# A change to a kernel

A Trainium2 kernel in Tile for eight cores. Each change is traced through the code before it is run; then its result is given, and at the end why.

## The inputs

From the reference program:

~~~python
D_MODEL = 1024
BATCH = 1
SEQ = 256
DEPTH = 1
DEC_BATCH = 1
DEC_SEQ = 2048
PAST_LEN = 128
D_MIX = D_MODEL
N_MIXERS = 4
D_BRANCH = D_MIX // N_MIXERS
N_GROUPS = 4
D_GROUP = D_BRANCH // N_GROUPS
POOL_WINDOWS = (2, 4, 8, 16)
CHUNK = 128
GRID_W = 64
NA_KH_MAX = 8
NA_KW = 16
N_IN_SLICES = 11
D_IN = N_IN_SLICES * D_BRANCH
RMS_EPS = 1e-6
LN_EPS = 1e-5
kernel_name = "hybrid_parallel_group_encoder"
_first_inputs = setup_float32
_narrow_inputs = setup_float32
_drawn_inputs = setup_float32
def setup_float32(seed: int = 0) -> dict:
    key = jax.random.key(0)
    ks = jax.random.split(key, 17)
    f32 = jnp.float32
    n = lambda k, s: jax.random.normal(k, s, f32)
    return {
        "x_prompt": n(ks[0], (BATCH, SEQ, D_MODEL)),
        "x_sample": n(ks[1], (DEC_BATCH, DEC_SEQ, D_MODEL)),
        "c_prompt": n(ks[2], (BATCH, D_MODEL)),
        "c_sample": n(ks[3], (DEC_BATCH, D_MODEL)),
        "norm_g": 1.0 + 0.02 * n(ks[4], (DEPTH, D_MODEL)),
        "w_ada": n(ks[5], (DEPTH, D_MODEL, 3 * D_MODEL)) * (0.5 * D_MODEL ** -0.5),
        "b_ada": 0.02 * n(ks[6], (DEPTH, 3 * D_MODEL)),
        "w_in": n(ks[7], (DEPTH, D_MODEL, D_IN)) * D_MODEL ** -0.5,
        "w_out": n(ks[8], (DEPTH, D_MIX, D_MODEL)) * D_MIX ** -0.5,
        "pool_w": n(ks[9], (DEPTH, N_GROUPS, D_GROUP, D_GROUP)) * D_GROUP ** -0.5,
        "pool_scale": 1.0 + 0.02 * n(ks[10], (DEPTH, D_BRANCH)),
        "sgu_norm_g": 1.0 + 0.02 * n(ks[11], (DEPTH, D_BRANCH)),
        "sgu_w": n(ks[12], (DEPTH, N_GROUPS, CHUNK, CHUNK)) * CHUNK ** -0.5,
        "sgu_b": 1.0 + 0.02 * n(ks[13], (DEPTH, N_GROUPS, CHUNK)),
        "fnet_w": n(ks[14], (DEPTH, N_GROUPS, D_GROUP, D_GROUP)) * D_GROUP ** -0.5,
        "na_rpb": 0.1 * n(ks[15], (DEPTH, N_GROUPS, 2 * NA_KH_MAX - 1, 2 * NA_KW - 1)),
        "final_norm_g": 1.0 + 0.02 * n(ks[16], (D_MODEL,)),
    }
def setup_float32(seed=0):
    import zlib
    import numpy as np
    out = dict(_first_inputs(seed))
    spreads = {}
    factors = {'norm_g': 8.0,
     'b_ada': 4.513,
     'pool_scale': 8.0,
     'sgu_norm_g': 8.0,
     'sgu_b': 8.0,
     'na_rpb': 8.0,
     'final_norm_g': 2.864}
    for name, (base, spread) in spreads.items():
        noise = np.random.default_rng([zlib.crc32(name.encode()), seed]).standard_normal(out[name].shape)
        drawn = base * np.exp(spread * noise) if base else spread * noise
        out[name] = __import__('jax').numpy.asarray(drawn.astype(out[name].dtype))
    for name, factor in factors.items():
        out[name] = (out[name] * factor).astype(out[name].dtype)
    return out
def setup_float32(seed=0):
    out = dict(_narrow_inputs(seed))
    wider = {'pool_scale': 4.62,
     'sgu_norm_g': 6.08,
     'sgu_b': 6.27,
     'na_rpb': 7.51,
     'final_norm_g': 3.37}
    for name, times in wider.items():
        mean = out[name].mean()
        out[name] = (mean + times * (out[name] - mean)).astype(out[name].dtype)
    return out
def setup_float32(seed=0):
    import zlib
    import numpy as np
    out = dict(_drawn_inputs(seed))
    spreads = {}
    factors = {}
    for name, (base, spread) in spreads.items():
        noise = np.random.default_rng([zlib.crc32(name.encode()), seed]).standard_normal(out[name].shape)
        drawn = base * np.exp(spread * noise) if base else spread * noise
        out[name] = __import__('jax').numpy.asarray(drawn.astype(out[name].dtype))
    for name, factor in factors.items():
        out[name] = (out[name] * factor).astype(out[name].dtype)
    return out
def setup_inputs():
    return {k: jnp.asarray(v).astype(jnp.bfloat16) for k, v in setup_float32(0).items()}
~~~

## The kernel

This version passes the check below. Parts that the changes do not touch are left out, as marked.

~~~python
import numpy as np
import ml_dtypes
from concourse import mybir
import concourse.bass as bass
from concourse.libnrt import PhysicalAddress, get_dma_mask_from_physical, logical_to_physical_core_id
BF = mybir.dt.bfloat16
F32 = mybir.dt.float32
AF = mybir.ActivationFunctionType
ALU = mybir.AluOpType
AX = ("core_a", "core_b", "hbm")
G8 = [list(range(8))]
NEG = -1.0e30
# ... lines 13 to 15 left out
    return np.ascontiguousarray(np.asarray(a, dtype=np.float64).astype(np.float32)).astype(ml_dtypes.bfloat16)
def _tables():
# ... lines 18 to 20 left out
    lt = np.arange(8)[None, :, None]
    l = lt * 128 + p
    par, m = np.meshgrid(np.arange(2), np.arange(128), indexing="ij")
    ct = np.zeros((8, 128, 8, 2, 256))
# ... lines 25 to 50 left out
    for i in range(8):
        for g, w in enumerate((2, 4, 8, 16)):
            for L, n, o in ((2048, 256, 0), (256, 32, 256)):
                tt = n * i + np.arange(n)
                lo = np.clip(tt - w // 2, 0, L)
                hi = np.clip(tt - w // 2 + w, 0, L)
                ic[i, 64 * (g % 2):64 * (g % 2) + 64, g // 2, o:o + n] = 1.0 / (hi - lo)
    cm = np.zeros((128, 2, 40))
    for half in range(2):
        cc = 32 * half + 31 - np.arange(32)
# ... lines 61 to 64 left out
        cm[:, half] = np.tile(mm[:, (0 if half == 0 else 24):(40 if half == 0 else 64)], (4, 1))
# ... lines 66 to 73 left out
def kernel(tc, ins, outs):
    nc = tc.nc
    T = {k: nc.inline_tensor(v, name="tab_" + k) for k, v in _tables().items()}
    pid = nc.partition_id()
    POOLE = [mybir.EngineType.Pool]
    def popc(m):
        return bin(m).count("1")
    def phys(arm, rank):
# ... lines 82 to 91 stand in the diff
                   for s in range(8) for e in plan(s) if e[0] == r)
    import contextlib
    es = contextlib.ExitStack()
    with es:
        es.enter_context(tc.manual_schedule())
        sb = es.enter_context(tc.sbuf_pool(name="sb", bufs=1))
        wk = es.enter_context(tc.sbuf_pool(name="wk", bufs=2))
        ps = es.enter_context(tc.psum_pool(name="ps", bufs=8))
        def S(name, shape, dt=BF):
            return sb.tile(shape, dt, name=name)
        def P(shape, dt=F32, name="pb"):
            return ps.tile(shape, dt, name=name, tag="bank")
        xe = S("xe", [128, 2, 8, 256])
        wada = xe[:].rearrange("p a b c -> p (a b c)")[:, 0:3072].rearrange("p (k c) -> p k c", k=8)
        cvec = S("cvec", [128, 2, 8])
# ... lines 107 to 119 stand in the diff
        nc.gpsimd.dma_start(out=xt[48:56, 2, :], in_=ins["x_sample"][0, bass.ds((pid * 256 + 2040) % 2048, 8), :])
# ... lines 121 to 143 stand in the diff
        cmask = blob[:, 36:116].rearrange("p (h c) -> p h c", h=2)
        cs64 = blob[:, 116:372].rearrange("p (f c) -> p f c", f=2)
        icnt = blob[:, 372:948].rearrange("p (a c) -> p a c", a=2)
        dftp = blob[:, 948:1076].rearrange("p (l f c) -> p l f c", l=2, f=2)
# ... lines 148 to 150 left out
        for h in range(4):
            src = scr[0:1, 0:1]
            src = bass.AP(tensor=src.tensor, offset=src.offset + 64 - 24 + 465 * h, ap=[[1, 32], [31, 15], [1, 48]])
            nc.sync.dma_start(out=rtab[32 * h:32 * h + 32], in_=src)
        mhalf = S("mhalf", [128, 1], F32)
# ... lines 156 to 171 stand in the diff
        csil = S("csil", [128, 2, 8])
        nc.vector.scalar_tensor_tensor(out=csil[:], in0=cth[:], scalar=1.0, in1=cvec[:], op0=ALU.add, op1=ALU.mult)
        nc.vector.tensor_scalar(out=csil[:], in0=csil[:], scalar1=0.5, scalar2=None, op0=ALU.mult)
        mps = P([128, 3, 2])
        for t in range(3):
            for k in range(8):
# ... lines 178 to 219 stand in the diff
        nc.vector.scalar_tensor_tensor(out=amul[:], in0=modv[:, 8:16, :], scalar=1.0,
                                       in1=cols[:, 0:8].rearrange("p (k o) -> p k o", o=1).broadcast_to([128, 8, 2]),
# ... lines 222 to 234 stand in the diff
        bias = S("bias", [128, 4, 2, 8, 40])
        for a in range(4):
            nc.gpsimd.tensor_copy(out=bias[:, a], in_=btab[:, :, 3:11, :])
        nc.gpsimd.tensor_copy(out=pbias[:, :, bass.ds((pid % 2) * 24, 40)], in_=btab[:, bass.ds(pid % 2, 1), bass.ds(7 - pid // 2, 4), :].rearrange("p o r c -> p (o r) c"))
        def proj_ch(s, ct, n=288):
            p_ = P([128, 512])
            for k in range(8):
                nc.tensor.matmul(p_[:, 0:n], win[s][:, k, ct * 128:(ct + 1) * 128], hT[:, k, 0:n], start=(k == 0), stop=(k == 7))
            return p_
        def proj_tok(s, t):
            p_ = P([128, 512])
            for k in range(8):
                nc.tensor.matmul(p_[:, 0:256], hT[:, k, t * 128:t * 128 + 128], win[s][:, k, :], start=(k == 0), stop=(k == 7))
            return p_
        prm = P([128, 3, 2, 32])
        def proj_prm(i, s):
# ... lines 251 to 351 stand in the diff
                if hi <= lo:
                    continue
                v = bias[:, a, :, lo:hi, :]
# ... lines 355 to 363 stand in the diff
                nc.tensor.matmul(gps[:, k * 128:(k + 1) * 128], gb[:, 4 * hf + k, 0:1].broadcast_to([128, 128]), ident[:], start=True, stop=True)
            nc.scalar.copy(out=gB[:, hf * 512:(hf + 1) * 512], in_=gps[:])
        for ct in range(2):
            p_ = proj_ch(D_Q, ct)
            for hh in range(2):
                sl = slice(64 * hh, 64 * hh + 64)
                src = p_[sl, 0:288].rearrange("p (t q) -> p t q", q=32)[:, :, ::-1]
                if hh:
# ... lines 372 to 387 stand in the diff
            p_ = proj_ch(A_IN, ct, 320)
            nc.scalar.copy(out=abuf[:, ct, 8:264], in_=p_[:, 0:256])
            nc.scalar.copy(out=abufp[:, ct, 8:40], in_=p_[:, 256:288])
            nc.vector.tensor_tensor(out=abufp[:, ct, 0:8], in0=p_[:, 288:296], in1=hmask[:, 0:8], op=ALU.mult)
# ... lines 392 to 397 stand in the diff
            W = n + 16
            s2 = wk.tile([128, 2, 272], BF, name="s2")
            s4 = wk.tile([128, 2, 272], BF, name="s4")
            s8 = wk.tile([128, 272], BF, name="s8")
# ... lines 402 to 412 left out
        yT = S("yT", [128, 8, 288])
# ... lines 414 to 418 left out
        def f_gate(s, nm, ct):
            p_ = proj_ch(s, ct)
            def fin_():
                th = wk.tile([128, 288], BF, name="th")
                nc.scalar.activation(out=th[:], in_=p_[:, 0:288], func=AF.Tanh, scale=0.5)
                nc.vector.scalar_tensor_tensor(out=sg[nm][:, ct, :], in0=th[:], scalar=1.0, in1=p_[:, 0:288], op0=ALU.add, op1=ALU.mult)
                if nm == "b" and ct == 1:
                    nc.vector.tensor_tensor(out=u[:], in0=u[:], in1=sg["b"][:], op=ALU.mult)
# ... lines 427 to 434 stand in the diff
            if tiles[j] is None:
# ... lines 436 to 449 stand in the diff
            sc = wk.tile([128, 320], F32, name="sc")
            nm_ = wk.tile([128, 1], F32, name="nm_")
            fl = lambda ap: ap.rearrange("p r c -> p (r c)")
# ... lines 453 to 457 left out
            nc.vector.tensor_scalar(out=dg[:], in0=ident[:], scalar1=sm[:], scalar2=None, op0=ALU.mult)
            st_[j] = dg
        def att_tr(j):
# ... lines 461 to 470 stand in the diff
            pts = wk.tile([128, 4, 128], BF, name="pts")
            (nc.scalar.copy if j % 2 else nc.vector.tensor_copy)(out=pts[:, 0:nb], in_=pt[:, 0:nb])
            st_[j] = pts
        def att_pv(j):
            pts = st_[j]
            if tiles[j] is None:
# ... lines 477 to 483 stand in the diff
                return
            a, half = tiles[j]
            if half == 0:
                opst[a] = P([128, 2, 2, 64])
            ops = opst[a]
            vv = vE if a % 2 == 0 else vO
            for ct in range(2):
                for b in range(4):
                    nc.tensor.matmul(ops[:, ct, half, :], vv[:, a // 2 + b, ct * 128:(ct + 1) * 128], pts[:, b, ct * 64:ct * 64 + 64], start=(b == 0), stop=(b == 3))
            if half == 1:
# ... lines 494 to 555 stand in the diff
            nc.vector.scalar_tensor_tensor(out=yT[:, ct, :], in0=p_[:, 0:288], scalar=pscale[:, ct:ct + 1], in1=sg["a"][:, ct, :], op0=ALU.mult, op1=ALU.mult)
        for ct in range(2):
            p_ = P([128, 512])
            for f in range(2):
# ... lines 560 to 567 stand in the diff
            fs = wk.tile([128, 4], F32, name="fs")
            for c in range(2):
                nc.scalar.activation(out=junk[0:n, c * 512:(c + 1) * 512], in_=halves[c], func=AF.Square, accum_out=fs[0:n, c:c + 1])
# ... lines 571 to 582 left out
        nc.vector.tensor_tensor(out=rp[:], in0=po[:], in1=gb[:, :, 1:2].broadcast_to([128, 8, 32]), op=ALU.mult)
        nc.vector.tensor_tensor(out=rpb[:], in0=rp[:], in1=xpT[:], op=ALU.add)
        pot = P([32, 8, 128], BF)
# ... lines 586 to 591 stand in the diff
            for c in range(2):
                cs = slice(c * 512, (c + 1) * 512)
                p_ = P([128, 512])
# ... lines 595 to 598 left out
        with tc.collective(replica_groups=G8, shared_outs=gl, sems=3) as cc:
            for i in range(3):
# ... lines 601 to 604 left out
                for arm in tc.SwitchCoreId(POOLE, n=128):
                    r = arm.logical % 8
                    if i == 0:
                        send(cc, arm, 0, finp[32 * (r % 4):32 * (r % 4) + 32, r // 4, :], fo[2][0:32, :], cc.sems[0])
                    elif r:
                        send(cc, arm, 0, fin[i - 1][:, r, :], fo[i - 1], cc.sems[i])
            for i in range(3):
                for arm in tc.SwitchCoreId(POOLE, n=128):
                    if arm.logical % 8 == 0:
                        inc = sum(popc(get_dma_mask_from_physical(phys(arm, s_).phys, arm.pa.phys)) for s_ in range(0 if i == 0 else 1, 8))
                        cc.wait_inc(cc.sems[i], inc, acquire=[gl[i]])
# ... lines 616 to 620 left out
~~~

## The check

Each version is built for the chip and then run in the instruction-level simulator with its race detector on. The run must end, and the outputs must be finite and agree with the reference within bounds. A version can fail by a data race, a semaphore race, a deadlock, NaN or inf, wrong values, a read of memory that it has not written, or a refusal by the build. The simulator fills memory that was never written with NaN and refuses most reads of bytes that still belong to an earlier tile. Tile gives a tile its slot at its first write; tiles of one tag take their slots in the order in which the code first writes them, while other ready work may be reordered; a deadlock over slots is found when the kernel is built.

## Change 1, to the kernel above

~~~diff
--- before.py
+++ after.py
@@ -82,10 +82,11 @@
         base = arm.logical - arm.logical % 8
         return PhysicalAddress.from_phys(
             logical_to_physical_core_id(base + rank, arm.pa.node_id, trn_type="TRN2"), arm.pa.node_id)
-    def send(cc, arm, d, dst, src, sem):
+    def send(cc, arm, d, dst, src, sem, local=None):
         t = phys(arm, d)
-        cc.remote_dma(dst, src, remote_sem=sem, pid=t.pnc, routing_id=t.rid,
-                      dma_engine_mask=get_dma_mask_from_physical(arm.pa.phys, t.phys))
+        m = get_dma_mask_from_physical(arm.pa.phys, t.phys)
+        cc.remote_dma(dst, src, remote_sem=sem, pid=t.pnc, routing_id=t.rid, dma_engine_mask=m, local_sem=local)
+        return popc(m)
     def expect(arm, plan):
         r = arm.logical % 8
         return sum(popc(get_dma_mask_from_physical(phys(arm, s).phys, arm.pa.phys))
@@ -107,13 +108,12 @@
         xt = S("xt", [128, 3, 1024])
         bada = S("bada", [1, 384])
         wsrc = ins["w_ada"][0].rearrange("(p k) c -> p k c", k=8)
-        nc.sync.dma_start(out=wada[:, 0:4], in_=wsrc[:, 0:4])
         nc.scalar.dma_start(out=cvec[:, 0, :], in_=ins["c_sample"][0].rearrange("(p k) -> p k", k=8))
         nc.scalar.dma_start(out=cvec[:, 1, :], in_=ins["c_prompt"][0].rearrange("(p k) -> p k", k=8))
+        nc.sync.dma_start(out=wada[:, 0:4], in_=wsrc[:, 0:4])
+        nc.sync.dma_start(out=xt[:, 0, :], in_=ins["x_sample"][0, bass.ds(pid * 256, 128), :])
         nc.sync.dma_start(out=wada[:, 4:8], in_=wsrc[:, 4:8])
-        nc.scalar.dma_start(out=xt[:, 0, :], in_=ins["x_sample"][0, bass.ds(pid * 256, 128), :])
-        nc.scalar.dma_start(out=xt[:, 1, :], in_=ins["x_sample"][0, bass.ds(pid * 256 + 128, 128), :])
-        nc.sync.dma_start(out=bada[:], in_=ins["b_ada"][:, :])
+        nc.sync.dma_start(out=xt[:, 1, :], in_=ins["x_sample"][0, bass.ds(pid * 256 + 128, 128), :])
         nc.gpsimd.dma_start(out=xt[0:32, 2, :], in_=ins["x_prompt"][0, bass.ds(pid * 32, 32), :])
         nc.gpsimd.dma_start(out=xt[32:40, 2, :], in_=ins["x_prompt"][0, bass.ds((pid * 32 + 248) % 256, 8), :])
         nc.gpsimd.dma_start(out=xt[40:48, 2, :], in_=ins["x_prompt"][0, bass.ds((pid * 32 + 32) % 256, 8), :])
@@ -121,23 +121,24 @@
         nc.gpsimd.dma_start(out=xt[56:64, 2, :], in_=ins["x_sample"][0, bass.ds((pid * 256 + 256) % 2048, 8), :])
         ident = S("ident", [128, 128])
         nc.sync.dma_start(out=ident[:], in_=T["ident"][:, :])
+        nc.sync.dma_start(out=bada[:], in_=ins["b_ada"][:, :])
         rows = S("rows", [12, 128])
         nc.sync.dma_start(out=rows[0:8], in_=ins["norm_g"][0].rearrange("(k p) -> k p", p=128))
+        winb = S("winb", [128, 4, 8, 256])
+        A_IN, A_G, B_U, B_V, B_G, C_IN, C_G, D_Q, D_K, D_V, D_G = range(11)
+        ORDER = (D_K, D_V, C_IN, B_V, D_Q, A_IN, B_U, D_G, B_G, A_G, C_G)
+        win = {s: winb[:, i % 4] for i, s in enumerate(ORDER)}
+        def load_win(s):
+            nc.sync.dma_start(out=win[s], in_=ins["w_in"][0][:, s * 256:(s + 1) * 256].rearrange("(k p) c -> p k c", p=128))
+        load_win(D_K)
         nc.sync.dma_start(out=rows[8:10], in_=ins["pool_scale"][0].rearrange("(k p) -> k p", p=128))
         nc.sync.dma_start(out=rows[10:12], in_=ins["sgu_norm_g"][0].rearrange("(k p) -> k p", p=128))
-        winb = S("winb", [128, 6, 8, 256])
-        A_IN, A_G, B_U, B_V, B_G, C_IN, C_G, D_Q, D_K, D_V, D_G = range(11)
-        ORDER = (C_IN, B_V, D_V, D_K, D_Q, A_IN, B_U, B_G, D_G, A_G, C_G)
-        win = {s: winb[:, i % 6] for i, s in enumerate(ORDER)}
-        def load_win(s):
-            nc.sync.dma_start(out=win[s], in_=ins["w_in"][0][:, s * 256:(s + 1) * 256].rearrange("(k p) c -> p k c", p=128))
-        load_win(C_IN)
         scr = nc.dram_tensor("rpb_scr", [1, 2048], BF)
         zz = S("zz", [1, 128])
-        nc.gpsimd.memset(zz[:], 0.0)
-        nc.sync.dma_start(out=scr[0:1, 64:1924], in_=ins["na_rpb"].rearrange("o h a b -> o (h a b)"))
-        nc.sync.dma_start(out=scr[0:1, 0:64], in_=zz[0:1, 0:64])
-        nc.sync.dma_start(out=scr[0:1, 1924:2048], in_=zz[0:1, 0:124])
+        nc.vector.memset(zz[:], 0.0)
+        nc.gpsimd.dma_start(out=scr[0:1, 64:1924], in_=ins["na_rpb"].rearrange("o h a b -> o (h a b)"))
+        pad = scr[0:1, 0:1]
+        nc.gpsimd.dma_start(out=bass.AP(tensor=pad.tensor, offset=pad.offset, ap=[[2048, 1], [1924, 2], [1, 64]]), in_=zz[0:1, :].rearrange("o (a b) -> o a b", a=2))
         blob = S("blob", [128, 1076])
         nc.sync.dma_start(out=blob[:], in_=T["blob"][bass.ds(pid, 1)].rearrange("o p c -> (o p) c"))
         hmask = blob[:, 0:32]
@@ -156,16 +157,18 @@
         nc.vector.memset(mhalf[:], -0.5)
         ones = S("ones", [1, 2])
         nc.vector.memset(ones[:], 1.0)
+        dmy = S("dmy", [1, 2])
+        nc.scalar.activation(out=dmy[:], in_=ones[:], func=AF.Gelu_apprx_tanh)
         bdw = S("bdw", [128, 2, 2, 128])
-        nc.gpsimd.memset(bdw[:], 0.0)
+        nc.vector.memset(bdw[:], 0.0)
         qbd = S("qbd", [128, 2, 9, 4, 32])
-        nc.gpsimd.memset(qbd[:], 0.0)
+        nc.vector.memset(qbd[:], 0.0)
         pbias = S("pbias", [128, 4, 64])
-        nc.gpsimd.memset(pbias[:], NEG)
+        nc.vector.memset(pbias[:], NEG)
         pbufs = []
         for i in range(4):
             pb = S("pb%d" % i, [128, 8, 64])
-            nc.gpsimd.memset(pb[:], 0.0)
+            nc.vector.memset(pb[:], 0.0)
             pbufs.append(pb)
         cth = S("cth", [128, 2, 8])
         nc.scalar.activation(out=cth[:], in_=cvec[:], func=AF.Tanh, scale=0.5)
@@ -178,42 +181,74 @@
                 nc.tensor.matmul(mps[:, t, :], wada[:, k, t * 128:(t + 1) * 128], csil[:, :, k], start=(k == 0), stop=False)
             nc.tensor.matmul(mps[:, t, :], bada[0:1, t * 128:(t + 1) * 128], ones[:], start=False, stop=True)
         mod_s = S("mod_s", [128, 3, 2], F32)
-        nc.vector.tensor_copy(out=mod_s[:], in_=mps[:])
         junk = S("junk", [128, 1024])
+        junk2 = S("junk2", [128, 1024])
         ssq = S("ssq", [128, 3], F32)
         rstd = S("rstd", [128, 3], F32)
         xn = S("xn", [128, 3, 1024])
-        hraw = S("hraw", [128, 8, 320])
-        xpT = S("xpT", [128, 8, 32])
+        NTOK = (128, 128, 64)
+        nc.scalar.activation(out=junk[:], in_=xt[:, 0], func=AF.Square, accum_out=ssq[:, 0:1])
+        nc.vector.tensor_tensor_reduce(out=junk2[:], in0=xt[:, 1], in1=xt[:, 1], scale=1.0, scalar=0.0, op0=ALU.mult, op1=ALU.add, accum_out=ssq[:, 1:2])
+        nc.scalar.activation(out=junk[0:64], in_=xt[0:64, 2], func=AF.Square, accum_out=ssq[0:64, 2:3])
         for t in range(3):
-            n = 128 if t < 2 else 64
-            nc.scalar.activation(out=junk[0:n], in_=xt[0:n, t], func=AF.Square, accum_out=ssq[0:n, t:t + 1])
+            n = NTOK[t]
             nc.vector.tensor_scalar(out=rstd[0:n, t:t + 1], in0=ssq[0:n, t:t + 1], scalar1=1.0 / 1024, scalar2=1e-6, op0=ALU.mult, op1=ALU.add)
             nc.gpsimd.tensor_tensor(out=rstd[0:n, t:t + 1], in0=rstd[0:n, t:t + 1], in1=mhalf[0:n], op=ALU.pow)
+        nc.vector.tensor_copy(out=mod_s[:], in_=mps[:])
+        modl = S("modl", [128, 8, 6], F32)
+        landx = S("landx", [128, 8, 512])
+        vE = S("vE", [128, 6, 256])
+        kT = [S("kT%d" % ct, [128, 12, 64]) for ct in range(2)]
+        landkp = S("landkp", [128, 8, 64])
+        landpp = S("landpp", [128, 2, 768])
+        kp = S("kp", [128, 2, 32])
+        gx = S("gx", [128, 2, 256])
+        pp = S("pp", [32, 3, 256])
+        halo = [ap for tl in (kT[0], kT[1]) for ap in (tl[:, 0:4, :], tl[:, 8:12, :])] + [vE[:, 0:2, :], vE[:, 4:6, :]]
+        def plan_m(r):
+            return [((r + j) % 8, modl[:, r, :], mod_s[:].rearrange("p t i -> p (t i)")) for j in range(8)]
+        def plan_kv(r):
+            out = []
+            for d in range(8):
+                prv = d - 1 if d else 1
+                nxt = d + 1 if d < 7 else 6
+                for src_rank, s0 in ((prv, 0), (nxt, 8)):
+                    if src_rank == r:
+                        for ct in range(2):
+                            out.append((d, kT[ct][:, s0:s0 + 4, :], kT[ct][:, 4:8, :]))
+                        out.append((d, vE[:, s0 // 2:s0 // 2 + 2, :], vE[:, 2:4, :]))
+            for j in range(8):
+                out.append(((r + j) % 8, landkp[:, r, :], kp[:].rearrange("p a b -> p (a b)")))
+            return out
+        def plan_x(r):
+            return [((r + j) % 8, landx[:, r, :], gx[:].rearrange("p t c -> p (t c)")) for j in range(8)]
+        def plan_p(r):
+            return [((r + j) % 8, landpp[32 * (r % 4):32 * (r % 4) + 32, r // 4, :], pp[:].rearrange("p a b -> p (a b)")) for j in range(8)]
+        ces = es.enter_context(contextlib.ExitStack())
+        coll = ces.enter_context(tc.collective(replica_groups=G8, shared_outs=[modl[:], landx[:], landkp[:], landpp[:]] + halo, sems=5))
+        def exchange(plan, sem, acq):
+            for arm in tc.SwitchCoreId(POOLE, n=128):
+                r = arm.logical % 8
+                sent[r] += sum(send(coll, arm, d, dst, src, sem, coll.sems[4]) for d, dst, src in plan(r))
+                coll.wait_inc(sem, expect(arm, plan), acquire=acq)
+        sent = [0] * 8
+        exchange(plan_m, coll.sems[0], [modl[:]])
+        modv = modl[:].rearrange("p r (t i) -> p (r t) i", i=2)
+        tpA = [P([128, 4, 256], BF), P([128, 4, 256], BF)]
+        tpB = P([128, 8, 64], BF)
+        for t in range(3):
+            n = NTOK[t]
             nc.vector.tensor_scalar(out=xn[0:n, t], in0=xt[0:n, t], scalar1=rstd[0:n, t:t + 1], scalar2=None, op0=ALU.mult)
-            tp = P([128, 8, 128], BF)
+        for t in range(3):
+            n = NTOK[t]
             for k in range(8):
-                nc.tensor.transpose(tp[:, k, 0:n], xn[0:n, t, k * 128:(k + 1) * 128], ident[0:n, 0:n])
-            nc.vector.tensor_copy(out=hraw[:, :, t * 128:t * 128 + n], in_=tp[:, :, 0:n])
+                dst = tpA[k // 4][:, k % 4, t * 128:(t + 1) * 128] if t < 2 else tpB[:, k, :]
+                nc.tensor.transpose(dst, xn[0:n, t, k * 128:(k + 1) * 128], ident[0:n, 0:n])
         cps = P([128, 16], BF)
-        nc.tensor.transpose(cps[:, 0:12], rows[:], ident[0:12, 0:12])
+        nc.tensor.transpose(cps[:, 0:8], rows[0:8], ident[0:8, 0:8])
         cols = S("cols", [128, 16], F32)
-        nc.vector.tensor_copy(out=cols[:, 0:12], in_=cps[:, 0:12])
-        pscale = cols[:, 8:10]
-        sgug = cols[:, 10:12]
-        xpp = P([128, 8, 32], BF)
-        for k in range(8):
-            nc.tensor.transpose(xpp[:, k, :], xt[0:32, 2, k * 128:(k + 1) * 128], ident[0:32, 0:32])
-        nc.scalar.copy(out=xpT[:], in_=xpp[:])
-        modl = S("modl", [128, 8, 6], F32)
-        plan_m = lambda r: [((r + j) % 8, modl[:, r, :], mod_s[:].rearrange("p t i -> p (t i)")) for j in range(8)]
-        with tc.collective(replica_groups=G8, shared_outs=[modl[:]], sems=1) as cc:
-            for arm in tc.SwitchCoreId(POOLE, n=128):
-                for d, dst, src in plan_m(arm.logical % 8):
-                    send(cc, arm, d, dst, src, cc.sems[0])
-                cc.wait_inc(cc.sems[0], expect(arm, plan_m), acquire=[modl[:]])
-        modv = modl[:].rearrange("p r (t i) -> p (r t) i", i=2)
-        for s in ORDER[1:6]:
+        nc.vector.tensor_copy(out=cols[:, 0:8], in_=cps[:, 0:8])
+        for s in ORDER[1:4]:
             nc.vector.tensor_copy(out=win[s][0:1, 0, 0:1], in_=modl[0:1, 7, 0:1])
             load_win(s)
         amul = S("amul", [128, 8, 2], F32)
@@ -222,13 +257,14 @@
                                        op0=ALU.add, op1=ALU.mult)
         hT = S("hT", [128, 8, 320])
         for k in range(8):
+            src = tpA[k // 4][:, k % 4, :]
             if k % 2 == 0:
-                nc.vector.tensor_scalar(out=hT[:, k, 0:256], in0=hraw[:, k, 0:256], scalar1=amul[:, k, 0:1], scalar2=modv[:, k, 0:1], op0=ALU.mult, op1=ALU.add)
+                nc.vector.tensor_scalar(out=hT[:, k, 0:256], in0=src, scalar1=amul[:, k, 0:1], scalar2=modv[:, k, 0:1], op0=ALU.mult, op1=ALU.add)
             else:
-                nc.scalar.activation(out=hT[:, k, 0:256], in_=hraw[:, k, 0:256], func=AF.Identity, scale=amul[:, k, 0:1], bias=modv[:, k, 0:1])
+                nc.scalar.activation(out=hT[:, k, 0:256], in_=src, func=AF.Identity, scale=amul[:, k, 0:1], bias=modv[:, k, 0:1])
         for lo, hi, idx in ((256, 304, 1), (304, 320, 0)):
             n = hi - lo
-            nc.vector.tensor_tensor(out=hT[:, :, lo:hi], in0=hraw[:, :, lo:hi], in1=amul[:, :, idx:idx + 1].broadcast_to([128, 8, n]), op=ALU.mult)
+            nc.vector.tensor_tensor(out=hT[:, :, lo:hi], in0=tpB[:, :, lo - 256:hi - 256], in1=amul[:, :, idx:idx + 1].broadcast_to([128, 8, n]), op=ALU.mult)
             nc.vector.tensor_tensor(out=hT[:, :, lo:hi], in0=hT[:, :, lo:hi], in1=modv[:, 0:8, idx:idx + 1].broadcast_to([128, 8, n]), op=ALU.add)
         for half in range(2):
             nc.gpsimd.tensor_tensor(out=btab[:, half], in0=rtab[:, :, 8 - 8 * half:48 - 8 * half], in1=cmask[:, half:half + 1, :].broadcast_to([128, 15, 40]), op=ALU.add)
@@ -251,101 +287,19 @@
             for ct in range(2):
                 for k in range(8):
                     nc.tensor.matmul(prm[:, i, ct, :], win[s][:, k, ct * 128:(ct + 1) * 128], hT[:, k, 256:288], start=(k == 0), stop=(k == 7))
-        gx = S("gx", [128, 2, 256])
+        for ct in range(2):
+            p_ = proj_ch(D_K, ct)
+            nc.scalar.copy(out=kT[ct][:, 4:8, :].rearrange("p s c -> p (s c)"), in_=p_[:, 0:256])
+            nc.vector.tensor_copy(out=kp[:, ct, :], in_=p_[:, 256:288])
+        load_win(D_Q)
         for t in range(2):
-            p_ = proj_tok(C_IN, t)
-            nc.scalar.copy(out=gx[:, t, :], in_=p_[:, 0:256])
-        proj_prm(0, C_IN)
+            p_ = proj_tok(D_V, t)
+            nc.scalar.copy(out=vE[:, 2 + t, :], in_=p_[:, 0:256])
+        exchange(plan_kv, coll.sems[1], halo + [landkp[:]])
+        proj_prm(1, D_V)
+        load_win(A_IN)
         sguw = S("sguw", [128, 4, 128])
         nc.sync.dma_start(out=sguw[:], in_=ins["sgu_w"][0].rearrange("h p q -> p h q"))
-        load_win(B_U)
-        gv = S("gv", [128, 3, 256], F32)
-        for t in range(2):
-            p_ = proj_tok(B_V, t)
-            nc.scalar.activation(out=gv[:, t], in_=p_[:, 0:256], func=AF.Gelu_apprx_tanh)
-        proj_prm(1, B_V)
-        for which, nm in ((0, "pool_w"), (1, "fnet_w")):
-            for h in range(2):
-                nc.sync.dma_start(out=bdw[64 * h:64 * h + 64, which, :, 64 * h:64 * h + 64],
-                                  in_=ins[nm][0].rearrange("(ct h) c d -> h c ct d", h=2)[h])
-        load_win(B_G)
-        vown = S("vown", [128, 2, 256])
-        for t in range(2):
-            p_ = proj_tok(D_V, t)
-            nc.scalar.copy(out=vown[:, t, :], in_=p_[:, 0:256])
-        proj_prm(2, D_V)
-        bB = S("bB", [128, 2, 128])
-        for h in range(4):
-            nc.sync.dma_start(out=bB[64 * (h % 2):64 * (h % 2) + 64, h // 2, :], in_=ins["sgu_b"][0, h:h + 1, :].broadcast_to([64, 128]))
-        load_win(D_G)
-        prs = S("prs", [128, 3, 2, 32])
-        nc.vector.tensor_copy(out=prs[:], in_=prm[:])
-        prt = P([32, 3, 2, 128], BF)
-        for i in range(3):
-            for ct in range(2):
-                nc.tensor.transpose(prt[:, i, ct, :], prs[:, i, ct, :], ident[:])
-        pp = S("pp", [32, 2, 256])
-        nc.vector.tensor_copy(out=pp[:, 0, :], in_=prt[:, 0].rearrange("p a b -> p (a b)"))
-        nc.vector.tensor_copy(out=pp[:, 1, :], in_=prt[:, 2].rearrange("p a b -> p (a b)"))
-        nc.scalar.activation(out=gv[0:32, 2], in_=prt[:, 1].rearrange("p a b -> p (a b)"), func=AF.Gelu_apprx_tanh)
-        kown = S("kown", [128, 2, 256])
-        kp = S("kp", [128, 2, 32])
-        for ct in range(2):
-            p_ = proj_ch(D_K, ct)
-            nc.scalar.copy(out=kown[:, ct, :], in_=p_[:, 0:256])
-            nc.vector.tensor_copy(out=kp[:, ct, :], in_=p_[:, 256:288])
-        load_win(A_G)
-        vnt = S("vnt", [128, 3, 256])
-        mv = S("mv", [128, 3, 2], F32)
-        lrs = S("lrs", [128, 3], F32)
-        for t in range(3):
-            n = 128 if t < 2 else 32
-            st = wk.tile([128, 6], F32, name="st")
-            nc.vector.bn_stats(out=st[0:n], in_=gv[0:n, t])
-            nc.vector.bn_aggr(out=mv[0:n, t], in_=st[0:n])
-            nc.vector.tensor_scalar(out=lrs[0:n, t:t + 1], in0=mv[0:n, t, 1:2], scalar1=1e-5, scalar2=None, op0=ALU.add)
-        landx = S("landx", [128, 8, 512])
-        vE = S("vE", [128, 6, 256])
-        kT = [S("kT%d" % ct, [128, 12, 64]) for ct in range(2)]
-        landkp = S("landkp", [128, 8, 64])
-        landpp = S("landpp", [128, 2, 512])
-        landvn = S("landvn", [128, 256])
-        def plan_x(r):
-            return [((r + j) % 8, landx[:, r, :], gx[:].rearrange("p t c -> p (t c)")) for j in range(8)]
-        def plan_na(r):
-            out = []
-            for d in range(8):
-                prv = d - 1 if d else 1
-                nxt = d + 1 if d < 7 else 6
-                for src_rank, s0 in ((prv, 0), (d, 4), (nxt, 8)):
-                    if src_rank == r:
-                        out.append((d, vE[:, s0 // 2:s0 // 2 + 2, :], vown[:]))
-                        for ct in range(2):
-                            out.append((d, kT[ct][:, s0:s0 + 4, :], kown[:, ct, :].rearrange("p (s c) -> p s c", s=4)))
-            for j in range(8):
-                out.append(((r + j) % 8, landpp[32 * (r % 4):32 * (r % 4) + 32, r // 4, :], pp[:].rearrange("p a b -> p (a b)")))
-            for j in range(8):
-                out.append(((r + j) % 8, landkp[:, r, :], kp[:].rearrange("p a b -> p (a b)")))
-            for j in range(4):
-                out.append((4 * (r // 4) + (r + j) % 4, landvn[32 * (r % 4):32 * (r % 4) + 32, :], vnt[0:32, 2, :]))
-            return out
-        lands_na = [kT[0][:], kT[1][:], vE[:], landkp[:], landpp[:], landvn[:]]
-        with tc.collective(replica_groups=G8, shared_outs=[landx[:]] + lands_na, sems=2) as cc:
-            for arm in tc.SwitchCoreId(POOLE, n=128):
-                for d, dst, src in plan_x(arm.logical % 8):
-                    send(cc, arm, d, dst, src, cc.sems[0])
-            for t in range(3):
-                n = 128 if t < 2 else 32
-                nc.gpsimd.tensor_tensor(out=lrs[0:n, t:t + 1], in0=lrs[0:n, t:t + 1], in1=mhalf[0:n], op=ALU.pow)
-                nc.vector.tensor_scalar(out=vnt[0:n, t, :], in0=gv[0:n, t], scalar1=mv[0:n, t, 0:1], scalar2=lrs[0:n, t:t + 1], op0=ALU.subtract, op1=ALU.mult)
-            for arm in tc.SwitchCoreId(POOLE, n=128):
-                for d, dst, src in plan_na(arm.logical % 8):
-                    send(cc, arm, d, dst, src, cc.sems[1])
-                cc.wait_inc(cc.sems[1], expect(arm, plan_na), acquire=lands_na)
-                cc.wait_inc(cc.sems[0], expect(arm, plan_x), acquire=[landx[:]])
-        vO = S("vO", [128, 5, 256])
-        nc.gpsimd.dma_start(out=vO[0:64], in_=vE[64:128, 0:5, :])
-        nc.gpsimd.dma_start(out=vO[64:128], in_=vE[0:64, 1:6, :])
         nc.vector.tensor_copy(out=sel[:], in_=blob[:, 32:36])
         for a in range(4):
             for lo, hi, d0, c0 in ((0, 4 - a, 11, 0), (8 - a, 8, 3 - a, 2)):
@@ -355,9 +309,55 @@
                 nc.vector.tensor_scalar(out=v, in0=v, scalar1=sel[:, c0 + 1:c0 + 2], scalar2=None, op0=ALU.mult)
                 for half in range(2):
                     nc.vector.scalar_tensor_tensor(out=bias[:, a, half, lo:hi, :], in0=btab[:, half, d0:d0 + hi - lo, :], scalar=sel[:, c0:c0 + 1], in1=bias[:, a, half, lo:hi, :], op0=ALU.mult, op1=ALU.add)
+        for t in range(2):
+            p_ = proj_tok(C_IN, t)
+            nc.scalar.copy(out=gx[:, t, :], in_=p_[:, 0:256])
+        exchange(plan_x, coll.sems[2], [landx[:]])
+        proj_prm(0, C_IN)
+        load_win(B_U)
+        gv = S("gv", [128, 3, 256], F32)
+        for t in range(2):
+            p_ = proj_tok(B_V, t)
+            nc.scalar.activation(out=gv[:, t], in_=p_[:, 0:256], func=AF.Gelu_apprx_tanh)
+        proj_prm(2, B_V)
+        load_win(D_G)
+        for which, nm in ((0, "pool_w"), (1, "fnet_w")):
+            for h in range(2):
+                nc.sync.dma_start(out=bdw[64 * h:64 * h + 64, which, :, 64 * h:64 * h + 64],
+                                  in_=ins[nm][0].rearrange("(ct h) c d -> h c ct d", h=2)[h])
+        bB = S("bB", [128, 2, 128])
+        for h in range(4):
+            nc.sync.dma_start(out=bB[64 * (h % 2):64 * (h % 2) + 64, h // 2, :], in_=ins["sgu_b"][0, h:h + 1, :].broadcast_to([64, 128]))
+        prs = S("prs", [128, 3, 2, 32])
+        nc.vector.tensor_copy(out=prs[:], in_=prm[:])
+        prt = P([32, 3, 2, 128], BF)
+        for i in range(3):
+            for ct in range(2):
+                nc.tensor.transpose(prt[:, i, ct, :], prs[:, i, ct, :], ident[:])
+        nc.scalar.activation(out=gv[0:32, 2], in_=prt[:, 2].rearrange("p a b -> p (a b)"), func=AF.Gelu_apprx_tanh)
+        nc.vector.tensor_copy(out=pp[:, 0:2, :].rearrange("p a b -> p (a b)"), in_=prt[:, 0:2].rearrange("p a b c -> p (a b c)"))
+        vnt = S("vnt", [128, 2, 256])
+        mv = S("mv", [128, 3, 2], F32)
+        lrs = S("lrs", [128, 3], F32)
+        for t in range(3):
+            n = 128 if t < 2 else 32
+            st = wk.tile([128, 6], F32, name="st")
+            nc.vector.bn_stats(out=st[0:n], in_=gv[0:n, t])
+            nc.vector.bn_aggr(out=mv[0:n, t], in_=st[0:n])
+            nc.vector.tensor_scalar(out=lrs[0:n, t:t + 1], in0=mv[0:n, t, 1:2], scalar1=1e-5, scalar2=None, op0=ALU.add)
+            nc.gpsimd.tensor_tensor(out=lrs[0:n, t:t + 1], in0=lrs[0:n, t:t + 1], in1=mhalf[0:n], op=ALU.pow)
+        for t in (2, 0, 1):
+            n = 128 if t < 2 else 32
+            dst = vnt[:, t, :] if t < 2 else pp[:, 2, :]
+            nc.vector.tensor_scalar(out=dst, in0=gv[0:n, t], scalar1=mv[0:n, t, 0:1], scalar2=lrs[0:n, t:t + 1], op0=ALU.subtract, op1=ALU.mult)
+        exchange(plan_p, coll.sems[3], [landpp[:]])
+        vO = S("vO", [128, 5, 256])
+        nc.gpsimd.dma_start(out=vO[0:64], in_=vE[64:128, 0:5, :])
+        nc.gpsimd.dma_start(out=vO[64:128], in_=vE[0:64, 1:6, :])
         gb = S("gb", [128, 8, 2])
         nc.vector.tensor_scalar(out=gb[:], in0=modv[:, 16:24, :], scalar1=0.5, scalar2=None, op0=ALU.mult)
-        gB = hraw[:].rearrange("p a b -> p (a b)")[:, 0:1024]
+        gBt = S("gBt", [128, 1024])
+        gB = gBt[:]
         for hf in range(2):
             gps = P([128, 512])
             for k in range(4):
@@ -372,16 +372,7 @@
                     nc.scalar.mul(out=qbd[sl, ct, :, 2 * ct + hh, :], in_=src, mul=0.125)
                 else:
                     nc.vector.tensor_scalar(out=qbd[sl, ct, :, 2 * ct + hh, :], in0=src, scalar1=0.125, scalar2=None, op0=ALU.mult)
-        load_win(C_G)
-        wout = S("wout", [128, 8, 1024])
-        dft = S("dft", [128, 8, 2, 256])
-        fng = S("fng", [128, 1024])
-        dsrc = T["dft"][bass.ds(pid, 1)].rearrange("o p a b c -> (o p) a b c")
-        for i in range(4):
-            nc.sync.dma_start(out=wout[:, 2 * i:2 * i + 2], in_=ins["w_out"][0].rearrange("(k p) c -> p k c", p=128)[:, 2 * i:2 * i + 2])
-        for i in range(2):
-            nc.sync.dma_start(out=dft[:, 4 * i:4 * i + 4], in_=dsrc[:, 4 * i:4 * i + 4])
-        nc.sync.dma_start(out=fng[:], in_=ins["final_norm_g"][:].rearrange("(o d) -> o d", o=1).broadcast_to([128, 1024]))
+        load_win(B_G)
         abuf = S("abuf", [128, 2, 272])
         abufp = S("abufp", [128, 2, 48])
         for ct in range(2):
@@ -392,6 +383,26 @@
             nc.vector.tensor_tensor(out=abufp[:, ct, 40:48], in0=p_[:, 296:304], in1=hmask[:, 8:16], op=ALU.mult)
             nc.vector.tensor_tensor(out=abuf[:, ct, 0:8], in0=p_[:, 304:312], in1=hmask[:, 16:24], op=ALU.mult)
             nc.vector.tensor_tensor(out=abuf[:, ct, 264:272], in0=p_[:, 312:320], in1=hmask[:, 24:32], op=ALU.mult)
+        load_win(A_G)
+        xpT = S("xpT", [128, 8, 32])
+        wout = S("wout", [128, 8, 1024])
+        dft = S("dft", [128, 8, 2, 256])
+        fng = S("fng", [128, 1024])
+        dsrc = T["dft"][bass.ds(pid, 1)].rearrange("o p a b c -> (o p) a b c")
+        for i in range(4):
+            nc.sync.dma_start(out=wout[:, 2 * i:2 * i + 2], in_=ins["w_out"][0].rearrange("(k p) c -> p k c", p=128)[:, 2 * i:2 * i + 2])
+        for i in range(2):
+            nc.sync.dma_start(out=dft[:, 4 * i:4 * i + 4], in_=dsrc[:, 4 * i:4 * i + 4])
+        nc.sync.dma_start(out=fng[:], in_=ins["final_norm_g"][:].rearrange("(o d) -> o d", o=1).broadcast_to([128, 1024]))
+        xpp = P([128, 8, 32], BF)
+        for k in range(8):
+            nc.tensor.transpose(xpp[:, k, :], xt[0:32, 2, k * 128:(k + 1) * 128], ident[0:32, 0:32])
+        nc.scalar.copy(out=xpT[:], in_=xpp[:])
+        cps2 = P([128, 16], BF)
+        nc.tensor.transpose(cps2[:, 0:12], rows[:], ident[0:12, 0:12])
+        nc.vector.tensor_copy(out=cols[:, 8:12], in_=cps2[:, 8:12])
+        pscale = cols[:, 8:10]
+        sgug = cols[:, 10:12]
         pl = S("pl", [128, 2, 288])
         g_ = nc.gpsimd
         for buf, n, o in ((abuf, 256, 0), (abufp, 32, 256)):
@@ -427,8 +438,9 @@
             return fin_
         for ct in range(2):
             f_bu(ct)()
-        fill = [lambda ct=ct, s=s, nm=nm: f_gate(s, nm, ct) for s, nm in ((B_G, "b"), (D_G, "d"), (A_G, "a"), (C_G, "c")) for ct in range(2)]
-        tiles = [(a, half) for a in range(4) for half in range(2)] + [None]
+        load_win(C_G)
+        fill = [lambda ct=ct, s=s, nm=nm: f_gate(s, nm, ct) for s, nm in ((D_G, "d"), (B_G, "b"), (A_G, "a"), (C_G, "c")) for ct in range(2)]
+        tiles = [None] + [(a, half) for a in (0, 2, 1, 3) for half in range(2)]
         st_ = {}
         opst = {}
         def att_scores(j):
@@ -436,14 +448,14 @@
                 s_ps = P([128, 4, 64])
                 for ct in range(2):
                     nc.tensor.matmul(s_ps[:], qbd[:, ct, 8].rearrange("p h q -> p (h q)"), landkp[:, :, ct * 32:ct * 32 + 32], start=(ct == 0), stop=(ct == 1))
-                bb, W, pb = pbias[:], 256, pbufs[j % 4][:, 0:4, :]
+                bb, W, pb = pbias[:], 256, pbufs[3][:, 0:4, :]
             else:
                 a, half = tiles[j]
                 kc0 = 24 * half
                 s_ps = P([128, 8, 40])
                 for ct in range(2):
-                    nc.tensor.matmul(s_ps[:], qbd[:, ct, j].rearrange("p h q -> p (h q)"), kT[ct][:, a:a + 8, kc0:kc0 + 40], start=(ct == 0), stop=(ct == 1))
-                bb, W, pb = bias[:, a, half], 320, pbufs[half * 2 + a % 2][:, :, kc0:kc0 + 40]
+                    nc.tensor.matmul(s_ps[:], qbd[:, ct, 2 * a + half].rearrange("p h q -> p (h q)"), kT[ct][:, a:a + 8, kc0:kc0 + 40], start=(ct == 0), stop=(ct == 1))
+                bb, W, pb = bias[:, a, half], 320, pbufs[half * 2 + a // 2][:, :, kc0:kc0 + 40]
             st_[j] = (s_ps, bb, W, pb)
         def att_softmax(j):
             s_ps, bb, W, pb = st_[j]
@@ -461,10 +473,10 @@
             dg = st_[j]
             nb = 2 if tiles[j] is None else 4
             if tiles[j] is None:
-                pb = pbufs[j % 4]
+                pb = pbufs[3]
             else:
                 a, half = tiles[j]
-                pb = pbufs[half * 2 + a % 2]
+                pb = pbufs[half * 2 + a // 2]
             pt = P([128, 4, 128])
             for b in range(nb):
                 nc.tensor.matmul(pt[:, b, :], pb[:, 2 * b:2 * b + 2, :].rearrange("p r c -> p (r c)"), dg[:], start=True, stop=True)
@@ -477,7 +489,7 @@
                 ops = P([128, 2, 64])
                 for ct in range(2):
                     for b in range(2):
-                        nc.tensor.matmul(ops[:, ct, :], landpp[:, b, 256 + ct * 128:256 + (ct + 1) * 128], pts[:, b, ct * 64:ct * 64 + 64], start=(b == 0), stop=(b == 1))
+                        nc.tensor.matmul(ops[:, ct, :], landpp[:, b, 256 + ct * 128:384 + ct * 128], pts[:, b, ct * 64:ct * 64 + 64], start=(b == 0), stop=(b == 1))
                 for hh in range(2):
                     sl = slice(64 * hh, 64 * hh + 64)
                     nc.vector.tensor_tensor(out=yT[sl, 6:8, 256:288], in0=ops[sl, :, 32 * hh:32 * hh + 32][:, :, ::-1], in1=sg["d"][sl, :, 256:288], op=ALU.mult)
@@ -494,62 +506,71 @@
                 for hh in range(2):
                     sl = slice(64 * hh, 64 * hh + 64)
                     nc.vector.tensor_tensor(out=yT[sl, 6:8, a * 64:a * 64 + 64].rearrange("p c (h q) -> p c h q", q=32), in0=ops[sl, :, :, 32 * hh:32 * hh + 32][:, :, :, ::-1], in1=sg["d"][sl, :, a * 64:a * 64 + 64].rearrange("p c (h q) -> p c h q", q=32), op=ALU.mult)
+        lx = landx[:].rearrange("p r (t c) -> p (r t) c", t=2)
+        cw = S("cw", [128, 2, 2, 128])
+        sc_s = float(1.0 / np.sqrt(2048.0 * 64.0))
+        sc_p = float(1.0 / np.sqrt(256.0 * 64.0))
+        pq = S("pq", [128, 2, 2, 288])
+        def f_fold():
+            nc.vector.tensor_tensor(out=xe[:, 0], in0=lx[:, 0:8, :], in1=lx[:, 8:16, :], op=ALU.add)
+            nc.vector.tensor_tensor(out=xe[:, 1], in0=lx[:, 0:8, :], in1=lx[:, 8:16, :], op=ALU.subtract)
+        def f_cw():
+            cwps = P([128, 2, 2, 128])
+            for f in range(2):
+                for ct in range(2):
+                    nc.tensor.matmul(cwps[:, f, ct, :], cs64[:, f, :], bdw[:, 1, ct, :], start=True, stop=True)
+            nc.scalar.copy(out=cw[:], in_=cwps[:])
+        def f_dft(ct, f):
+            p_ = P([128, 512])
+            for par in range(2):
+                for lt in range(8):
+                    nc.tensor.matmul(p_[:, par * 128:(par + 1) * 128], xe[:, par, lt, ct * 128:(ct + 1) * 128], dft[:, lt, f, par * 128:(par + 1) * 128], start=(lt == 0), stop=(lt == 7))
+            for lt in range(2):
+                nc.tensor.matmul(p_[:, 256:288], landpp[:, lt, ct * 128:(ct + 1) * 128], dftp[:, lt, f, :], start=(lt == 0), stop=(lt == 1))
+            def fin_():
+                nc.scalar.mul(out=pq[:, f, ct, 0:256], in_=p_[:, 0:256], mul=sc_s)
+                nc.scalar.mul(out=pq[:, f, ct, 256:288], in_=p_[:, 256:288], mul=sc_p)
+            return fin_
+        swT = S("swT", [128, 4, 128])
+        swTp = S("swTp", [128, 4, 32])
+        bBp = S("bBp", [128, 2, 32])
+        landvn = S("landvn", [128, 256])
+        def f_sgu0():
+            swps = P([128, 4, 128], BF)
+            for h in range(4):
+                nc.tensor.transpose(swps[:, h, :], sguw[:, h, :], ident[:])
+            nc.scalar.copy(out=swT[:], in_=swps[:])
+            nc.vector.tensor_copy(out=swTp[:], in_=swT[:, :, bass.ds((pid % 4) * 32, 32)])
+            nc.vector.tensor_copy(out=bBp[:], in_=bB[:, :, bass.ds((pid % 4) * 32, 32)])
+            nc.vector.tensor_copy(out=landvn[:], in_=landpp[:, bass.ds(pid // 4, 1), 512:768].rearrange("p o c -> p (o c)"))
+        def f_sgu(ct):
+            p_ = P([128, 2, 256])
+            q_ = P([128, 64])
+            for t in range(2):
+                nc.tensor.matmul(p_[:, t, :], vnt[:, t, ct * 128:(ct + 1) * 128], swT[:, 2 * ct:2 * ct + 2, :], start=True, stop=True)
+            nc.tensor.matmul(q_[:], landvn[:, ct * 128:(ct + 1) * 128], swTp[:, 2 * ct:2 * ct + 2, :], start=True, stop=True)
+            def fin_():
+                for hh in range(2):
+                    sl = slice(64 * hh, 64 * hh + 64)
+                    nc.vector.scalar_tensor_tensor(out=yT[sl, 2 + ct, 0:256].rearrange("p (t q) -> p t q", t=2), in0=p_[sl, :, hh * 128:hh * 128 + 128], scalar=sgug[sl, ct:ct + 1], in1=bB[sl, ct:ct + 1, :].broadcast_to([64, 2, 128]), op0=ALU.mult, op1=ALU.add)
+                    nc.vector.scalar_tensor_tensor(out=yT[sl, 2 + ct, 256:288], in0=q_[sl, hh * 32:hh * 32 + 32], scalar=sgug[sl, ct:ct + 1], in1=bBp[sl, ct, :], op0=ALU.mult, op1=ALU.add)
+                nc.vector.tensor_tensor(out=yT[:, 2 + ct, :], in0=yT[:, 2 + ct, :], in1=u[:, ct, :], op=ALU.mult)
+            return fin_
+        extra = {1: [f_sgu0], 2: [f_fold, f_cw], 4: [lambda: f_sgu(0)], 5: [lambda: f_sgu(1)], 7: [lambda: f_dft(0, 0)], 8: [lambda: f_dft(0, 1)], 9: [lambda: f_dft(1, 0)], 10: [lambda: f_dft(1, 1)]}
         NT = len(tiles)
         for j in range(NT + 2):
             if j < NT:
                 att_scores(j)
                 att_softmax(j)
-            fe = fill[j]() if j < len(fill) else None
+            fe = [fill[j]()] if j < len(fill) else []
+            fe += [g() for g in extra.get(j, [])]
             if 1 <= j <= NT:
                 att_tr(j - 1)
-            if fe:
-                fe()
+            for f in fe:
+                if f:
+                    f()
             if 2 <= j:
                 att_pv(j - 2)
-        lx = landx[:].rearrange("p r (t c) -> p (r t) c", t=2)
-        nc.vector.tensor_tensor(out=xe[:, 0], in0=lx[:, 0:8, :], in1=lx[:, 8:16, :], op=ALU.add)
-        nc.vector.tensor_tensor(out=xe[:, 1], in0=lx[:, 0:8, :], in1=lx[:, 8:16, :], op=ALU.subtract)
-        cwps = P([128, 2, 2, 128])
-        for f in range(2):
-            for ct in range(2):
-                nc.tensor.matmul(cwps[:, f, ct, :], cs64[:, f, :], bdw[:, 1, ct, :], start=True, stop=True)
-        cw = S("cw", [128, 2, 2, 128])
-        nc.scalar.copy(out=cw[:], in_=cwps[:])
-        sc_s = float(1.0 / np.sqrt(2048.0 * 64.0))
-        sc_p = float(1.0 / np.sqrt(256.0 * 64.0))
-        pq = S("pq", [128, 2, 2, 288])
-        for ct in range(2):
-            for f in range(2):
-                p_ = P([128, 512])
-                for par in range(2):
-                    for lt in range(8):
-                        nc.tensor.matmul(p_[:, par * 128:(par + 1) * 128], xe[:, par, lt, ct * 128:(ct + 1) * 128], dft[:, lt, f, par * 128:(par + 1) * 128], start=(lt == 0), stop=(lt == 7))
-                for lt in range(2):
-                    nc.tensor.matmul(p_[:, 256:288], landpp[:, lt, ct * 128:(ct + 1) * 128], dftp[:, lt, f, :], start=(lt == 0), stop=(lt == 1))
-                nc.scalar.mul(out=pq[:, f, ct, 0:256], in_=p_[:, 0:256], mul=sc_s)
-                nc.scalar.mul(out=pq[:, f, ct, 256:288], in_=p_[:, 256:288], mul=sc_p)
-        swps = P([128, 4, 128], BF)
-        for h in range(4):
-            nc.tensor.transpose(swps[:, h, :], sguw[:, h, :], ident[:])
-        swT = S("swT", [128, 4, 128])
-        nc.scalar.copy(out=swT[:], in_=swps[:])
-        swTp = S("swTp", [128, 4, 32])
-        nc.vector.tensor_copy(out=swTp[:], in_=swT[:, :, bass.ds((pid % 4) * 32, 32)])
-        bBp = S("bBp", [128, 2, 32])
-        nc.vector.tensor_copy(out=bBp[:], in_=bB[:, :, bass.ds((pid % 4) * 32, 32)])
-        for ct in range(2):
-            for t in range(3):
-                n = 128 if t < 2 else 32
-                p_ = P([128, 512])
-                if t < 2:
-                    nc.tensor.matmul(p_[:, 0:256], vnt[:, t, ct * 128:(ct + 1) * 128], swT[:, 2 * ct:2 * ct + 2, :], start=True, stop=True)
-                else:
-                    nc.tensor.matmul(p_[:, 0:64], landvn[:, ct * 128:(ct + 1) * 128], swTp[:, 2 * ct:2 * ct + 2, :], start=True, stop=True)
-                for hh in range(2):
-                    sl = slice(64 * hh, 64 * hh + 64)
-                    bsrc = bB[sl, ct, :] if t < 2 else bBp[sl, ct, :]
-                    nc.vector.scalar_tensor_tensor(out=yT[sl, 2 + ct, t * 128:t * 128 + n], in0=p_[sl, hh * n:hh * n + n], scalar=sgug[sl, ct:ct + 1], in1=bsrc, op0=ALU.mult, op1=ALU.add)
-        nc.vector.tensor_tensor(out=yT[:, 2:4, :], in0=yT[:, 2:4, :], in1=u[:], op=ALU.mult)
         for ct in range(2):
             p_ = P([128, 512])
             nc.tensor.matmul(p_[:, 0:288], bdw[:, 0, ct, :], pl[:, ct, :], start=True, stop=True)
@@ -560,8 +581,8 @@
                 nc.tensor.matmul(p_[:, 0:288], cw[:, f, ct, :], pq[:, f, ct, :], start=(f == 0), stop=(f == 1))
             nc.vector.tensor_tensor(out=yT[:, 4 + ct, 0:256].rearrange("p (m r) -> p r m", r=2), in0=p_[:, 0:256].rearrange("p (r m) -> p r m", r=2), in1=sg["c"][:, ct, 0:256].rearrange("p (m r) -> p r m", r=2), op=ALU.mult)
             nc.vector.tensor_tensor(out=yT[:, 4 + ct, 256:288], in0=p_[:, 256:288], in1=sg["c"][:, ct, 256:288], op=ALU.mult)
-        fin = [wout[:], winb[:].rearrange("p a b c -> p (a b c)")[:, 0:8192].rearrange("p (r d) -> p r d", r=8)]
-        finp = winb[:, 4].rearrange("p a b -> p (a b)").rearrange("p (t d) -> p t d", t=2)
+        fin = [wout[:], winb[:].rearrange("p a b c -> p (a b c)").rearrange("p (r d) -> p r d", r=8)]
+        finp = hT[:].rearrange("p a b -> p (a b)")[:, 0:2048].rearrange("p (t d) -> p t d", t=2)
         fo = [xn[:, t] for t in range(3)]
         KO = (0, 1, 2, 3, 6, 7, 4, 5)
         def out_norm(t, halves, n):
@@ -586,6 +607,10 @@
         for j in range(8):
             nc.tensor.transpose(pot[:, j, :], rpb[:, j, :], ident[:])
         potf = pot[:].rearrange("p a b -> p (a b)")
+        for arm in tc.SwitchCoreId(POOLE, n=128):
+            r = arm.logical % 8
+            coll.wait_inc(coll.sems[4], sent[r], acquire_for_writing=[mod_s[:], kp[:], gx[:], pp[:], kT[0][:, 4:8, :], kT[1][:, 4:8, :], vE[:, 2:4, :]], block_collective=True)
+        ces.close()
         gl = [finp, fin[0], fin[1]]
         halves = [[], []]
         for t in range(2):
~~~

### Trace

1. Hunks in order, no judgement.
   - `send` gains `local`, passes `local_sem=`, and returns `popc(m)`.
   - The load order is changed. `winb` shrinks from 6 to 4 slots, and `ORDER` is changed.
   - `scr` padding becomes one two-piece DMA on the gpsimd queue. Memsets move to Vector, and a dummy Gelu (`dmy`) is added.
   - RMS: one square sum moves to `tensor_tensor_reduce`. Transposes stay in PSUM (`tpA`, `tpB`). `cols` is split over `cps` and `cps2`.
   - One long collective `coll` with 5 semaphores replaces two. `exchange`, `sent`, `plan_m/kv/x/p`, `pp` [32,3,256] and `landpp` [128,2,768] are new. `kown`/`vown` become `kT`/`vE` middles.
   - Blocks are reordered, and `gB` gets its own tile.
   - Attention puts `None` first, orders `a` as 0, 2, 1, 3, and uses `pbufs[half*2 + a//2]`, with `pbufs[3]` for `None`.
   - DFT and SGU become `extra` fillers.
   - `finp` aliases `hT`, `fin[1]` aliases the whole of `winb`, and a final `wait_inc(coll.sems[4], sent[r], ...)` precedes `ces.close()`.

2. `scr` bounds. The padding now covers 0..63 and 1924..1987. The `rtab` read starts at 64-24+465h. For h=3 its last element is 40+1395+31+14*31+47 = 1947, below 1988. `zz` has 128 elements viewed as 2 by 64. No unwritten element is read.

3. `winb` slots, index modulo 4: D_K 0, D_V 1, C_IN 2, B_V 3, D_Q 0, A_IN 1, B_U 2, D_G 3, B_G 0, A_G 1, C_G 2. Does a load come before the last reader of the old slice? D_Q follows `proj_ch(D_K)`. A_IN follows `proj_prm(1, D_V)`. B_U follows `proj_prm(0, C_IN)`. D_G follows `proj_prm(2, B_V)`. B_G follows the D_Q loop, A_G the A_IN loop, and C_G the `f_bu` calls. The fill order D_G, B_G, A_G, C_G uses those slots. These reads are written before each overwrite.

4. PSUM shapes. `tpA` is 4*256*2 = 2048 bytes, exactly one bank; `tpB` is 1024 bytes. `mps`, two `tpA`, `tpB` and `cps` make five first writes; `prm` is first written only at `proj_prm(1, D_V)`. In a middle attention trip, j=4, there are `s_ps`, the gate tile, two SGU tiles, `pt` and one or two `ops`, each with readers in that trip or the next. Eight slots are enough on this count. The transposes are bf16 with even runs on 4-byte boundaries, the condition the Trainium skill's PSUM page gives for each element landing at its own address.

5. Is the prompt data consistent? `prm` index 0 is C_IN, 1 D_V, 2 B_V. `pp[:, 0:2]` takes `prt[:, 0:2]`, and `pp[:, 2]` gets the normalized B_V. `landpp` columns are therefore 0..255 C, 256..511 V, 512..767 vn. `att_pv` reads `256 + ct*128 : 384 + ct*128`, the DFT 0..255, and `landvn` 512..767. These agree.

6. `plan_kv`: rank 1 serves d=0 as both `prv` and `nxt`, giving ranges 0:4 and 8:12. Rank 6 does likewise for d=7. The middles 4:8 and 2:4 are local copies. Every part of `kT` and `vE` has a writer.

7. Receive waits. `exchange` waits on `sem` for `expect(arm, plan)`, which is recomputed for each arm from the ranks whose plan targets it. It holds no state between arms, so the receive count is one core's own.

8. Local completion. The lines are `sent = [0] * 8`, then inside `for arm in tc.SwitchCoreId(POOLE, n=128)`: `r = arm.logical % 8` and `sent[r] += sum(send(...))`. How often is `sent[r]` increased per exchange? The loop body is Python that builds one switch arm per core identity. `n=128`, the reduction modulo 8, and `base = arm.logical - arm.logical % 8` all say that arms cover logical cores 0..127. For r=0 the arms are 0, 8, ..., 120: sixteen of them.

9. Numbers by hand, with one engine bit per send as a unit. In `plan_m` rank 0 has 8 sends. Arm 0 makes `sent[0]` 8, arm 8 makes it 16, a middle arm 64 makes it 72, and arm 120 makes it 128. The chip executes only its own arm, so its `sems[4]` receives 8 units. The same happens for `plan_kv`, `plan_x` and `plan_p`. With m bits per mask, both figures scale; the ratio remains sixteen when the masks repeat by group.

10. Is the running total cut back anywhere? The consumer is `coll.wait_inc(coll.sems[4], sent[r], acquire_for_writing=[...], block_collective=True)`, built after all four exchanges, so each arm uses the fully accumulated number. No printed line resets or divides `sent`. Could something else increment `sems[4]`? Remote increments use `sem`, which is `sems[0]` to `sems[3]`; only `local_sem` names `sems[4]`, for this core's own sends. Each core's semaphore thus stops near one sixteenth of the awaited value. Pool waits for ever, and the final sends on Pool come behind that wait. This does not depend on timing.

11. Remaining places: attention scratch. `pbufs[3]` is zeroed once. `None` at j=0 writes `pbufs[3][:, 0:4, :]`, all 64 columns. Tile (2,1) then has index 1*2+2//2 = 3 and writes only `[:, :, 24:64]`. `att_tr` reads both rows with all 64 columns, so columns 0..23 of rows 0..3 hold prompt probabilities. `pbias` opens columns `(pid % 2) * 24` to +40, so on even `pid` those columns are nonzero and multiply `vv` rows that should weigh nothing. Previously `None` was last and used `pbufs[0]`, so nothing followed it. Part of the softmax is left out, but the `pb` views and the single memset are printed. This is a wrong-value fault for (2,1) and (3,1) on even cores.

12. Other aliases. `finp` takes 2048 of the 2560 elements in `hT`, whose last readers are the gate projections. `fin[1]` needs 4*8*256 = 8192 elements, exactly all of `winb`. `u` is multiplied by the B gate at j=3, before `f_sgu(0)` at j=4. `sg["d"]` is complete at j=1, before the first `att_pv` at j=2. These close.

13. Two faults stand. The stale `pbufs[3]` columns would give wrong finite numbers, but only when the run ends and the outputs are compared. The `sent` total, summed over sixteen arms per rank, makes the wait on `sems[4]` unreachable on every schedule, so that wait is met first. The forecast is a hang at the wait before `ces.close()`.

Verdict before the run: it deadlocks (chance of passing: 3 in 100).

### Result

The version deadlocked.

~~~text
concourse.bass_interp.DeadlockException: Deadlock detected!
 Core 4 deadlocked waiting for Sem105 (collective_4_88), sem=456 is_ge 7296 in instruction I-8090
 Core 4 deadlocked waiting for Sem118 (DVE_88), sem=159 is_ge 165 in instruction I-7199
 Core 1
~~~

## Trying a fix

Steps 8 to 10 found it: Core 4's Sem105 holds 456, while I-8090 awaits 7296, exactly sixteen times as much. Totals need one entry per arm.logical. The DVE_88 wait is likely downstream; the message is cut at Core 1. Step 11's stale pbufs[3] needs a separate buffer.

~~~diff
--- before.py
+++ after.py
@@ -167,5 +167,5 @@
         nc.vector.memset(pbias[:], NEG)
         pbufs = []
-        for i in range(4):
+        for i in range(5):
             pb = S("pb%d" % i, [128, 8, 64])
             nc.vector.memset(pb[:], 0.0)
@@ -230,7 +230,7 @@
             for arm in tc.SwitchCoreId(POOLE, n=128):
                 r = arm.logical % 8
-                sent[r] += sum(send(coll, arm, d, dst, src, sem, coll.sems[4]) for d, dst, src in plan(r))
+                sent[arm.logical] = sent.get(arm.logical, 0) + sum(send(coll, arm, d, dst, src, sem, coll.sems[4]) for d, dst, src in plan(r))
                 coll.wait_inc(sem, expect(arm, plan), acquire=acq)
-        sent = [0] * 8
+        sent = {}
         exchange(plan_m, coll.sems[0], [modl[:]])
         modv = modl[:].rearrange("p r (t i) -> p (r t) i", i=2)
@@ -449,5 +449,5 @@
                 for ct in range(2):
                     nc.tensor.matmul(s_ps[:], qbd[:, ct, 8].rearrange("p h q -> p (h q)"), landkp[:, :, ct * 32:ct * 32 + 32], start=(ct == 0), stop=(ct == 1))
-                bb, W, pb = pbias[:], 256, pbufs[3][:, 0:4, :]
+                bb, W, pb = pbias[:], 256, pbufs[4][:, 0:4, :]
             else:
                 a, half = tiles[j]
@@ -474,5 +474,5 @@
             nb = 2 if tiles[j] is None else 4
             if tiles[j] is None:
-                pb = pbufs[3]
+                pb = pbufs[4]
             else:
                 a, half = tiles[j]
@@ -609,6 +609,5 @@
         potf = pot[:].rearrange("p a b -> p (a b)")
         for arm in tc.SwitchCoreId(POOLE, n=128):
-            r = arm.logical % 8
-            coll.wait_inc(coll.sems[4], sent[r], acquire_for_writing=[mod_s[:], kp[:], gx[:], pp[:], kT[0][:, 4:8, :], kT[1][:, 4:8, :], vE[:, 2:4, :]], block_collective=True)
+            coll.wait_inc(coll.sems[4], sent[arm.logical], acquire_for_writing=[mod_s[:], kp[:], gx[:], pp[:], kT[0][:, 4:8, :], kT[1][:, 4:8, :], vE[:, 2:4, :]], block_collective=True)
         ces.close()
         gl = [finp, fin[0], fin[1]]
~~~

Each arm now awaits only its own four exchanges, so core 4 should await the 456 it received. A fifth buffer costs 1024 bytes per partition, less than the shrink of winb freed, and leaves columns 0 to 23 of pbufs[3] zero. The risks are a fault after the old hang, such as a race over the new aliases, or another cause behind the DVE wait. Passing is likelier than not. Chance of passing: 76 in 100.

The patched version passed the check.

The pass bears out the count per arm: the blocking wait stays and is now met, so the patch cures the hang. No overlap is given up. The fifth buffer rests on the printed `pb` views and memset, while the lines of `att_softmax` that write `pb` are left out, and it was not tested alone; "needs a separate buffer" is too strong, since zeroing columns 0 to 23 again after the `None` tile is read would also do. Its rows 4 to 7 go unused. The patched version was not run on a chip.

## Why change 1 failed

A total of a core's own sends that every switch arm adds to as it is built has to be kept apart for each arm, because a core executes one arm only. Before the change no such total existed: the receive counts come from `expect(arm, plan)` or `inc`, computed afresh in each arm. With `block_collective=True` the wait is a real Pool instruction, so a chip would hang too; the Trainium skill's page on debugging hangs lists unsatisfiable semaphore waits as a cause.

The trace in hindsight. The forecast was right, and for the right cause. Steps 8 to 10 decided it, and they hold. Step 1 lists `plan_m` and `plan_x` as new, but the removed lines of the diff already define both. Step 7 says that `exchange` waits; without `block_collective=True`, `wait_inc` itself only declares the count, and this core's later uses of the `acquire=` buffers wait for it. Step 9 left open whether the ratio stays sixteen, "when the masks repeat by group"; the message settles it for core 4, where step 10's "near one sixteenth" becomes exact.

The second fault, step 11, is inferred from the printed `pb` views and memset, since the lines that write `pb` are left out. No run showed it alone, because the deadlock comes first. The patched version does not have it: `pbufs[4]` serves the `None` tile alone, in scores and in `att_tr`.

To carry over. When a Python counter of a core's own sends is accumulated inside a loop that builds one arm per core, check that its key tells apart every arm that is built: a key taken modulo the group size sums the cores of all groups, and a wait for that sum can never be met. Without `block_collective=True` the hang would still come, at the end of the kernel at the latest, where every announced count is waited for.
